# A change to a kernel

A Trainium2 kernel in raw Bass. Each change is traced through the code before it is run; then its result is given, and at the end why.

## The inputs

From the reference program:

~~~python
D_MODEL = 1024
BATCH = 1
SEQ = 1024
DEPTH = 1
CHUNK = 64
CONV_CH = D_MODEL // 2
CONV_WIDTH = 31
RET_HEADS = 8
RET_DV = (D_MODEL // 2) // RET_HEADS
RET_DK = RET_DV // 2
D_MIX = CONV_CH + RET_HEADS * RET_DV
N_MEM = 256
XATTN_HEADS = 4
XATTN_HEAD_DIM = D_MODEL // XATTN_HEADS
D_FF = 4 * D_MODEL
ROPE_BASE = 10000.0
EPS = 1e-6
IN_SPLITS = (CONV_CH, CONV_CH, RET_HEADS * RET_DK, RET_HEADS * RET_DK, RET_HEADS * RET_DV, RET_HEADS * RET_DV)
D_IN = sum(IN_SPLITS)
GRID_W = 64
CTX_LEN = 256
N_HEADS = 8
N_KV_HEADS = 2
HEAD_DIM = 64
GQA_GROUP = N_HEADS // N_KV_HEADS
ATT_WIDTH = N_HEADS * HEAD_DIM
KV_WIDTH = N_KV_HEADS * HEAD_DIM
CONV_WIDTH_2 = D_MODEL - ATT_WIDTH
CONV_GROUPS = 8
CONV_K = 3
WINDOW = 128
BLOCK = 128
ROPE_THETA = 10000.0
N_EXPERTS = 16
EC_CAPACITY_FACTOR = 2
D_EXPERT = 1024
IN_WIDTH = ATT_WIDTH + 2 * KV_WIDTH + 3 * CONV_WIDTH_2
_drawn_inputs = setup_inputs
def setup_inputs(seed=0):
    out = dict(first_inputs(seed))
    for name, value in second_inputs(seed + 1).items():
        if name != "x":
            out[name + "_2"] = value
    return out
def setup_inputs(seed=0):
    import zlib
    import numpy as np
    out = dict(_drawn_inputs(seed))
    spreads = {}
    factors = {'norm_mix_w': 2.868,
     'conv_b': 3.204,
     'conv_ln_w': 5.297,
     'conv_ln_b': 6.616,
     'ret_gn_w': 6.232,
     'norm_xattn_w': 8.0,
     'norm_mem_w': 8.0,
     'norm_mlp_w': 3.073,
     'ctx_2': 3.867,
     'b_ada_2': 4.615,
     'sink_2': 8.0,
     'g_ffn_2': 3.066}
    for name, (base, spread) in spreads.items():
        noise = np.random.default_rng([zlib.crc32(name.encode()), seed]).standard_normal(out[name].shape)
        drawn = base * np.exp(spread * noise) if base else spread * noise
        out[name] = __import__('jax').numpy.asarray(drawn.astype(out[name].dtype))
    for name, factor in factors.items():
        out[name] = (out[name] * factor).astype(out[name].dtype)
    return out
~~~

## The kernel

This version passes the check below. Parts that the changes do not touch are left out, as marked.

~~~python
from contextlib import ExitStack
import numpy as np
import concourse.bass as bass
from concourse import mybir
from concourse.alu_op_type import AluOpType as ALU
ACT = mybir.ActivationFunctionType
F32 = mybir.dt.float32
F32R = mybir.dt.float32r
BF16 = mybir.dt.bfloat16
I32 = mybir.dt.int32
U32 = mybir.dt.uint32
AX = mybir.AxisListType.X
P = 128
S = 1024
D = 1024
NT = S // P
# ... lines 17 to 29 left out
CTX = 256
# ... lines 31 to 48 left out
def shape_constants():
# ... lines 50 to 60 left out
    for n, f in enumerate((np.cos, np.sin)):
# ... lines 62 to 77 left out
def build(nc, x, mem, positions, norm_mix_w, w_in, conv_w, conv_b, conv_ln_w, conv_ln_b, ret_gn_w, w_out,
# ... lines 79 to 81 left out
    mod_d = nc.dram_tensor("mod_rows", (2, 6 * D), F32, kind="Internal").ap()
# ... lines 83 to 86 left out
    K = 1024
# ... lines 88 to 90 left out
    O_S = O_R + 80 * K + 512
    O_T = O_S + 7 * K + 256
    def at(name, shape, dt, off):
        return nc.alloc_sbuf_tensor_at(name, shape, dt, offset=off)
# ... lines 95 to 111 left out
    MKB = at("masks_bf16", [P, 2, P], BF16, o)
# ... lines 113 to 117 left out
    assert o <= O_T, (o, O_T)
# ... lines 119 to 122 left out
    U = at("conv_in", [P, 4, S + PADT], F32, O_R)
    YC = at("conv_out", [P, 4, S], F32, O_R + 16 * K + 512)
# ... lines 125 to 130 left out
    o = O_T
# ... lines 132 to 138 left out
    RMK = at("ret_mask", [P, HR * P], F32, O_T + 1088)
# ... lines 140 to 143 left out
    VEC = at("vector_rows", [37, 512], F32, O_T + 1088)
    C8 = at("c_rows", [16, P], F32, O_T + 32 * 2 + 512)
# ... lines 146 to 162 left out
    MX = at("mem_rows", [P, 2, D], F32, O_T)
# ... lines 164 to 173 left out
    PX = at("x_probs", [P, 2, 512], F32, O_T)
    PT = at("x_probs_T", [P, 2, 4, P], F32, O_T + 4 * K)
    UH = at("hidden_hi", [P, 4, S], F32R, O_R)
    UL = at("hidden_lo", [P, 4, S], F32R, O_R + 16 * K)
    UF = at("hidden_f32", [P, 2, 512], F32, O_T)
    ADR = at("ada_w", [P, 2, 2, 512], F32, O_R + 32 * K + 512)
    ADS = at("ada_sums", [P, 2, 2, 512], F32, O_R + 40 * K + 512)
    MODB = at("mod_out", [66, 2, 512], F32, O_T + 4 * K)
    GF = at("gain_row_final", [P, D], F32, O_T + 4 * K)
    JUNK = at("squares_row", [P, D], F32, O_T)
    GC = at("ctx_gain_row", [P, D], F32, O_R + 24 * K + 512)
    SHC = at("ctx_shift_row", [P, D], F32, O_R + 28 * K + 512)
    QR = at("rotated", [P, 2, 512], F32, O_T)
    RT2 = at("rotary_tmp", [P, 4, 256], F32, O_T + 4 * K)
    KS = at("w_k_parts", [P, 2, 512], F32R, O_T)
    QRT = at("w_q_rows", [P, NT, 512], F32, O_R + 32 * K + 512)
    KHH = at("w_k_hi_T", [P, 2, CTX + S], F32R, O_R + 48 * K + 512)
    KLO = at("w_k_lo_T", [P, 2, CTX + S], F32R, O_R + 58 * K + 512)
    QST = at("w_q_parts", [P, 2, 8, P], F32R, O_R)
    QSF = at("w_q_parts_f32", [P, 2, 8, P], F32, O_R)
    V2 = at("w_v", [P, 10, P], F32, O_R + 68 * K + 512)
    U2 = at("short_conv_in", [P, 4, S + 2], F32, O_R)
    C2 = at("short_conv_out", [P, 4, S], F32, O_R + 16 * K + 512)
    o = O_R + 73 * K + 512
    RLX = at("w_inverse_sums", [P, 4, 2, AD], F32, o); o += 2048
    M2 = at("w_max", [P, 64], F32, o); o += 256
    NM2 = at("w_minus_max", [P, 64], F32, o); o += 256
    L2 = at("w_sum", [P, 64], F32, o); o += 256
    ES2 = at("w_sink_exp", [P, 64], F32, o); o += 256
    RLT = at("w_inverse_sums_T", [P, 512], F32, o); o += 2048
    assert o <= O_S
    P2 = at("w_probs", [P, 2, 640], F32, O_T)
# ... lines 206 to 212 stand in the diff
    T1 = at("gated", [P, 2, 512], F32, O_T)
    HTR = at("router_in_T", [P, 2, 8, P], F32, O_R + 8 * K)
    o = O_R + 20 * K
    WR = at("router_w", [P, 8, NE], F32, o); o += 512
    RST = at("router_stats", [P, 4, 8], F32, o); o += 128
    REX = at("router_exp", [P, 2, NE], F32, o); o += 128
    SOT = at("slot_of_token", [P, NT, NE], F32, o); o += 512
    RSEL = at("token_and_gate", [P, NT, NE, 5], BF16, o); o += 1280
    IOTA = at("slot_numbers", [P, CAP], F32, o); o += 512
    GGS = at("chosen", [P, NE, 5], F32, o); o += 320
    TIDF = at("chosen_token", [P, NE], F32, o); o += 64
    GVT = at("chosen_gate", [P, NE], F32, o); o += 64
    assert o <= O_R + 23 * K + 512
    o = O_R + 28 * K
    AFFALL = at("affinity", [P, NT, 32], F32, o); o += 1024
    LST = at("affinity_lists", [P, 2 * P], F32, o)
    SOP = at("slot_parts", [P, 2, NT, NE], F32, o); o += 1024
    SRT = at("sorted_lists", [P, CAP], F32, o); o += 512
    MRG = at("other_list", [P, CAP], F32, o); o += 512
    GRST = at("gate_rest", [P, NT, NE], F32, O_R + 62 * K + 512)
    MSK = at("chosen_masks", [P, 2, NT, NE], BF16, o)
    BIT = at("merged_lists", [P, 2, CAP], F32, o); o += 1024
    assert o <= O_R + 32 * K
# ... lines 236 to 242 left out
    XTL = at("expert_rows_T_lo", [P, 8, P], F32R, O_T)
    EWH = [at(f"expert_w_hi{i}", [P, 4, D], F32R, a) for i, a in enumerate((O_RAW, O_R + 32 * K + 512, O_R + 64 * K + 512))]
# ... lines 245 to 255 left out
    PAIR = [nc.alloc_psum_tensor(f"banks{2 * i}{2 * i + 1}", [P, 1024], F32) for i in range(4)]
    BK = [PAIR[i // 2][:, 512 * (i % 2):512 * (i % 2 + 1)] for i in range(8)]
    with ExitStack() as stack:
        def sem(name):
            return stack.enter_context(nc.semaphore(name))
# ... lines 261 to 283 left out
        T_QK, T_V, T_G = plan(8, "d"), plan(8, "a"), plan(8, "a")
# ... lines 285 to 341 left out
        def split_hi(b, off=0, width=512, js=range(4)):
            for j in js:
# ... lines 344 to 350 left out
                nc.scalar.activation(WH[:, 2 * j:2 * j + 2, 0:width], raw[:, half, 2 * (j % 2):2 * (j % 2) + 2, 0:width],
                                     ACT.Copy).then_inc(w_hi, 1)
# ... lines 353 to 386 left out
        def gemm_features(b, n0, before=None, after=None, off=0):
# ... lines 388 to 404 left out
        def gemm_pair(b, n0, col, begins, ends, after=None):
# ... lines 406 to 426 left out
        def norm_rows(i, src, shift=None, gain=GAIN, dst=None):
            nc.vector.wait_ge(nm_sd, i + 1)
            dlink(nc.vector.reciprocal(RS[:, i:i + 1], SD[:, i:i + 1]))
            xn = XN[:, i % 2, :] if dst is None else dst
# ... lines 431 to 443 left out
                    k = 4 * hb + c
                    m = nc.tensor.transpose(BK[4 + q % banks][:, c * P:(c + 1) * P], (XN[:, i % 2, :] if src is None else src)[:, k * P:(k + 1) * P], IDN)
                m.then_inc(nm_tp, 1)
        def norm_hi(i, dst):
            for hb in range(2):
                q = 2 * i + hb
                nc.scalar.wait_ge(nm_tp, q + 1)
                nc.scalar.activation(dst[:, 4 * hb:4 * hb + 4, :], BK[4 + q % 4][:, :].rearrange("p (c n) -> p c n", c=4),
                                     ACT.Copy).then_inc(nm_hi, 1)
        def norm_lo(i, hi, dst):
            for hb in range(2):
                q = 2 * i + hb
                nc.vector.wait_ge(nm_hi, q + 1)
                nc.vector.tensor_tensor(dst[:, 4 * hb:4 * hb + 4, :],
                                        BK[4 + q % 4][:, :].rearrange("p (c n) -> p c n", c=4),
                                        hi[:, 4 * hb:4 * hb + 4, :], ALU.subtract).then_inc(nm_lo, 1)
        def query_rows(t):
            return QRT[:, (t + 4) % NT, :].rearrange("p (h f) -> p h f", f=AD)
        def query_parts(t, kv):
            hi, lo = (slice(0, AD), slice(AD, P)) if kv == 0 else (slice(AD, P), slice(0, AD))
            return QST[:, t % 2, 4 * kv:4 * kv + 4, hi], QST[:, t % 2, 4 * kv:4 * kv + 4, lo]
        def local_tiles(t):
            return list(range(max(t - 1, 0), min(t + 2, NT)))
# ... lines 467 to 476 stand in the diff
            return AH[:, :, tok(t)]
        def a_lo(t):
            return AL[:, :, tok(t)]
        def plain_stats(j, src, junk=JUNK):
            if j >= 1:
                nc.scalar.wait_ge(pl_sd, j)
            nc.scalar.activation(junk[:, :], src, ACT.Square, accum_out=SS[:, 44 + j:45 + j]).then_inc(pl_sq, 1)
            nc.scalar.wait_ge(pl_sq, j + 1)
            nc.scalar.activation(SD[:, 44 + j:45 + j], SS[:, 44 + j:45 + j], ACT.Sqrt, bias=EPSC[:, 0:1],
                                 scale=1.0 / D).then_inc(pl_sd, 1)
        def plain_rows(j, rows):
            nc.vector.wait_ge(pl_sd, j + 1)
            dlink(nc.vector.reciprocal(RS[:, 44 + j:45 + j], SD[:, 44 + j:45 + j]))
            nc.vector.scalar_tensor_tensor(out=rows, in0=rows, scalar=RS[:, 44 + j:45 + j], in1=GF[:, :],
                                           op0=ALU.mult, op1=ALU.mult).then_inc(pl_x, 1)
        def key_blocks(y):
            return 5 if 0 < y // 8 < 7 else 4
        def probs_at(n):
            return PAIR[2][:, n * P:(n + 1) * P] if n < FRONT else PAIR[2][:, 512 + (n - FRONT) * P:512 + (n - FRONT + 1) * P]
        def front_probs(y):
            act, g = nc.scalar, y // 4
            act.wait_ge(at_t, y + 1)
            if g >= 2:
                act.wait_ge(at_o, g - 1)
            act.activation(PT4[:, g % 2, 0:FRONT, y % 4, :], PAIR[2][:, 0:FRONT * P].rearrange("p (n q) -> p n q", n=FRONT),
                           ACT.Copy).then_inc(at_ca, 1)
        def back_probs(y):
# ... lines 504 to 507 left out
            dve.tensor_copy(PT4[:, g % 2, FRONT:n, y % 4, :],
                            PAIR[2][:, 512:512 + (n - FRONT) * P].rearrange("p (n q) -> p n q", n=n - FRONT)).then_inc(at_c, 1)
# ... lines 510 to 555 left out
        ret_s, ret_st, ret_y, ret_kv, ret_state = (sem(s) for s in ("ret_s", "ret_masked", "ret_y_sum", "ret_kv_sum", "ret_state_new"))
        ret_yg, ret_sq, ret_var, ret_sd, ret_yn, ret_ty, ret_hi, ret_lo = (
            sem(s) for s in ("ret_y_gated", "ret_sq", "ret_var", "ret_sd", "ret_yn", "ret_ty", "ret_hi", "ret_lo"))
        ret_gg, ret_in = sem("ret_gate_gained"), sem("ret_consts_in")
        ln_mean, ln_d, ln_sq, ln_var, ln_sd, ln_rstd, ln_yn, ln_silu, ln_hi, ln_lo = (
            sem("ln_" + s) for s in ("mean", "d", "sq", "var", "sd", "rstd", "yn", "silu", "hi", "lo"))
        x2_in = [sem(f"x_again{t}") for t in range(NT)]
        rows_in = sem("mem_and_ctx_rows_in")
        xa_s, xa_m, xa_e, xa_p, xa_t, xa_pt, xa_o, xa_hi, xa_lo = (
            sem("xa_" + s) for s in ("scores", "max_then_query_lo", "exp_then_query_hi", "probs", "probs_T_then_query_T",
                                     "copied_then_query_copied", "out", "hi", "lo"))
        qs_lo, qs_hi, qs_tp, qs_cp, QS0 = xa_m, xa_e, xa_t, xa_pt, 16
        u_sq, u_hi, u_lo = sem("hidden_squared"), sem("hidden_hi_made"), sem("hidden_lo_made")
        mod_in, gain_made = sem("mod_rows_in"), sem("gain_made")
        wr_in, gt2_in = sem("router_w_in"), sem("gate_row2_in")
        pl_sq, pl_sd, pl_x = sem("final_sum"), sem("final_rms"), sem("final_rows")
        x_saved = sem("x_saved")
        rt_tp, rt_cp, kz_zero = sem("rot_transposed"), sem("rot_copied"), sem("k_zeroed_then_slots")
        u2_pad, c2_n, c2_hi, c2_lo = sem("short_conv_pad_then_token_tiles"), sem("short_conv_ops_then_chosen"), sem("short_conv_hi"), sem("short_conv_lo")
        at_s, at_m, at_e, at_t, at_tb, at_c, at_ca, at_o = (
            sem("wa_" + s) for s in ("scores", "max", "exp", "probs_T_front", "probs_T_back", "copied_dve", "copied_act", "out_T"))
        FRONT = 3
        at_sx, at_es, at_rl, at_rt, at_rb, at_on, at_hi, at_lo = (
            sem("wa_" + s) for s in ("sink_sum", "sink_exp", "inverse", "inverse_T", "inverse_copied", "normed", "hi", "lo"))
# ... lines 580 to 586 stand in the diff
        xs_in, y_out = sem("expert_rows_in"), sem("expert_out_stored")
        ex_xl = sem("ex_rows_lo")
        W_SPLIT = 4 * (B_W2 + 2)
        POOL_LO = 3
        ex_xt, ex_xc, ex_sg, ex_he, ex_ht, ex_hc, ex_d, ex_y, ex_gv = (
            sem("ex_" + s) for s in ("rows_T", "rows_copied", "silu", "hidden", "hidden_T", "hidden_copied",
                                     "last_down", "out", "gate_col"))
        ex_u = sem("ex_last_up")
        LASTE = NE - 1
        def first_piece(e):
            return 8 + 12 * (e - 1)
        N15 = first_piece(LASTE)
        fin_out = sem("consts_then_final_out")
        BULK = [x_in[6], x_in[7], x_in[4], x_in[5], x_in[2], x_in[2], x_in[3], x_in[3]]
        BULK_COUNT = [32, 32, 272, 272, 304, 304, 304, 304]
        block = stack.enter_context(nc.Block())
        @block.sync
        def _(sp):
            for t in range(NT):
                sp.dma_start(X[:, t, :], x[0, tok(t), :]).then_inc(x_in[t], 16)
                if t == 0:
                    sp.dma_start(GAIN[:, :], norm_mix_w.partition_broadcast(P)).then_inc(cst_in, 16)
                    sp.dma_start(CST[:, CI:CI + P], consts[:, CI:CI + P]).then_inc(cst_in, 16)
# ... lines 610 to 686 left out
        def _(pool):
            def row(dst, src, s):
                nc.gpsimd.dma_start(dst, src.partition_broadcast(dst.shape[0])).then_inc(s, 16)
# ... lines 690 to 693 left out
            for n, v in enumerate((conv_b, conv_ln_w, conv_ln_b)):
# ... lines 695 to 698 left out
            row(SINK[:, :], sink_2[0], vec_in)
            for v in range(2):
                pool.dma_start(mod_d[v:v + 1, :], b_ada_2).then_inc(bias_in, 16)
# ... lines 702 to 708 left out
            row(GNW[:, :], ret_gn_w, ret_in)
# ... lines 710 to 739 left out
            row(GAIN[:, :], norm_xattn_w, gain_in)
# ... lines 741 to 745 left out
            row(GAIN[:, :], norm_mem_w, gain_in)
            pool.wait_ge(xa_lo, 16)
            row(GAIN[:, :], norm_mlp_w, gain_in)
            pool.wait_ge(nm_tp, 2 * N_B2)
            pool.wait_ge(bias_in, 32)
            def mod_store(f, i):
                pool.wait_ge(mod_made, 2 * (f - 1) + (i + 1))
                pool.sem_inc(pool_link, 1)
                pool.dma_start(mod_d[:, bass.ds(1024 * (f - 1) + 512 * i, 512)], MODB[64 * i:64 * i + 2, i, :],
# ... lines 755 to 767 left out
            ada_loads(1, first=True)
            with pool.Fori(2, NFB - 1) as f:
                ada_loads(f)
            mod_store(NFB - 2, 1)
            for n in range(2):
                pool.wait_ge(mod_out[n], 16 * (ADA_COLS // 2))
            row(GAIN[:, :], g_mix_2[0], mod_in)
            row(XN[:, 0, :], mod_d[0, D:2 * D], mod_in)
            row(SHIFT[:, :], mod_d[0, 0:D], mod_in)
            row(GF[:, :], norm_f_w, mod_in)
            pool.wait_ge(acc_ready, T_ML + 24 * NFB)
            pool.dma_start(CX[:, 0, :], ctx_2[0, tok(0), :]).then_inc(rows_in, 16)
            pool.dma_start(CX[:, 1, :], ctx_2[0, tok(1), :]).then_inc(rows_in, 16)
            row(GC[:, :], g_mix_2[0], rows_in)
            row(CSC[:, :], mod_d[1, D:2 * D], rows_in)
            row(SHC[:, :], mod_d[1, 0:D], rows_in)
            for t in range(NT):
                pool.wait_ge(pl_x, t + 1)
                pool.dma_start(xsave_d[tok(t), :], X[:, t, :]).then_inc(x_saved, 16)
            pool.wait_ge(x_saved, 16 * NT)
            pool.wait_ge(nm_xn, N_CTX)
            pool.memset(KLO[64:128, 0, :].bitcast(F32), 0.0).then_inc(kz_zero, 1)
            pool.memset(KLO[0:64, 1, :].bitcast(F32), 0.0).then_inc(kz_zero, 1)
            pool.wait_ge(kz_zero, 2)
# ... lines 792 to 800 stand in the diff
            row(SCT[:, :], mod_d[0, 4 * D:5 * D], mod_in)
            pool.wait_ge(at_lo, 8)
            for t in range(NT):
                pool.memset(RSEL[:, t, :, 0], float(P * t)).then_inc(u2_pad, 1)
            row(GAIN[:, :], g_ffn_2[0], mod_in)
            row(SHIFT[:, :], mod_d[0, 3 * D:4 * D], mod_in)
            for t in range(NT):
                pool.dma_start(X[:, t, :], xsave_d[tok(t), :]).then_inc(x2_in[t], 16)
            pool.dma_start(WR[:, :, :], w_router_2[0].rearrange("(k p) n -> p k n", p=P)).then_inc(wr_in, 16)
            for t in range(NT):
                pool.wait_ge(x3_new, t + 1)
                pool.dma_start(acc_d[tok(t), :], X[:, t, :]).then_inc(x3_out, 16)
                pool.wait_ge(nm_xn, N_EXP + t + 1)
                pool.dma_start(h2_d[tok(t), :], XN[:, t % 2, :]).then_inc(h2_out[t % 2], 16)
            row(GT2[:, :], mod_d[0, 5 * D:6 * D], gt2_in)
            pool.wait_ge(x3_out, 16 * NT)
            pool.wait_ge(rt_a, NT)
            aff = AFFALL[:, :, 0:NE]
            pool.tensor_copy(RSEL[:, :, :, 2], aff).then_inc(sel_r, 1)
            pool.wait_ge(sel_r, 3)
            pool.tensor_tensor(GRST[:, :, :], aff, RSEL[:, :, :, 2], ALU.subtract).then_inc(sel_r, 1)
            pool.wait_ge(sel_r, 4)
            pool.tensor_copy(RSEL[:, :, :, 3], GRST[:, :, :]).then_inc(sel_r, 1)
            pool.wait_ge(sel_r, 5)
            pool.tensor_tensor(RSEL[:, :, :, 4], GRST[:, :, :], RSEL[:, :, :, 3], ALU.subtract).then_inc(sel_r, 1)
            for n in range(POOL_LO):
                slot, c = n // 2, slice(2 * (n % 2), 2 * (n % 2) + 2)
                pool.wait_ge(w_hi, W_SPLIT + n + 1)
# ... lines 829 to 842 left out
            row(GF[:, :], g_final_2, gain_in)
# ... lines 844 to 857 left out
        def _(act):
# ... lines 859 to 888 left out
            for t in range(NT):
# ... lines 890 to 892 left out
                for h in range(HR):
                    c = slice(DV * h, DV * (h + 1))
                    i_ = act.activation(V[:, t, c], acc(T_V + t)[:, c], ACT.Copy, accum_out=VS[:, 0, h:h + 1])
                alink(i_)
                alink(act.activation(VS[:, 1, :], VS[:, 0, :], ACT.Copy, scale=-1.0 / DV))
# ... lines 898 to 904 left out
            def ret_copy(t):
# ... lines 906 to 910 left out
                act.activation(QKT[:, :, :], BK[4][:, :].rearrange("p (g n) -> p g n", g=4), ACT.Copy)
                for g in range(2):
                    for r in range(4):
                        i_ = act.activation(QBD[:, g, r, :], BK[4][:, g * P:(g + 1) * P], ACT.Copy, scale=RGQ[:, 2 + r:3 + r])
                i_.then_inc(ret_k, 1)
            def ret_hi_copy(t):
                act.wait_ge(ret_ty, t + 1)
                act.activation(AH[:, 4:8, tok(t)], back_bank(t)[:, :].rearrange("p (c n) -> p c n", c=4), ACT.Copy).then_inc(ret_hi, 1)
# ... lines 919 to 926 left out
            def ln_out(h):
# ... lines 928 to 933 left out
                act.activation(half(CH, h), half(SQ, h), ACT.Copy).then_inc(ln_hi, 1)
# ... lines 935 to 959 left out
            def query_copy(qb, m, n):
                h, c = m // 4, m % 4
                act.wait_ge(acc_ready, n + 1)
                act.activation(QT[:, 4 * qb + c, h * 512:(h + 1) * 512], acc(n), ACT.Copy).then_inc(acc_act, 1)
# ... lines 964 to 969 left out
            for kb in range(2):
                for c in range(4):
# ... lines 972 to 975 left out
                    act.activation(KX[:, 4 * kb + c, :], acc(n)[:, 0:MEM], ACT.Copy).then_inc(acc_act, 1)
            for vb in range(2):
                for m in range(2):
# ... lines 979 to 982 left out
                    act.activation(VX[:, m, 512 * vb:512 * (vb + 1)], acc(n), ACT.Copy).then_inc(acc_act, 1)
# ... lines 984 to 987 left out
            for u in range(16 + 2):
# ... lines 989 to 996 left out
                if 1 <= u <= 16:
# ... lines 998 to 1001 left out
                    act.activation(PT[:, w % 2, :, :], BK[6 + w % 2].rearrange("p (c n) -> p c n", c=4), ACT.Copy).then_inc(xa_pt, 1)
                if u >= 2:
# ... lines 1004 to 1006 left out
                    act.activation(AH[:, 4 * hp:4 * hp + 4, tok(t)], BK[w % 4].rearrange("p (c n) -> p c n", c=4),
                                   ACT.Copy).then_inc(xa_hi, 1)
            residual_act(B_XO, T_XO, N_MLP)
            def hidden_hi(m, f):
                h, c = m // 4, m % 4
                act.wait_ge(u_sq, f * 8 + m + 1)
                act.activation(UH[:, c, h * 512:(h + 1) * 512], UF[:, m % 2, :], ACT.Copy).then_inc(u_hi, 1)
# ... lines 1014 to 1023 left out
            def mod_copy(f, i, first=False):
# ... lines 1025 to 1028 left out
                act.activation(MODB[rows, i, :], BK[6 + i][rows, :], ACT.Copy).then_inc(mod_made, 1)
# ... lines 1030 to 1056 left out
            def key_copy(j):
# ... lines 1058 to 1061 left out
                ps = BK[4 + j % 4]
                i_ = tok(key_slot(j))
                act.activation(KHH[:, :, i_], ps[:, 0:2 * P].rearrange("p (v n) -> p v n", v=2), ACT.Copy)
                act.activation(KLO[0:64, 0, i_], ps[0:64, 2 * P:3 * P], ACT.Copy)
                act.activation(KLO[64:128, 1, i_], ps[64:128, 2 * P:3 * P], ACT.Copy).then_inc(rt_cp, 1)
# ... lines 1067 to 1071 left out
            for m in range(8):
# ... lines 1073 to 1078 left out
                act.activation(U2[:, c, 1 + h * 512:1 + (h + 1) * 512], acc(T_CG + m), ACT.Copy).then_inc(acc_act, 1)
                if m < 2:
                    key_copy(8 + m)
            def query_hi(t):
                act.wait_ge(acc_dve, freed(T_Q2 + t)[1])
                if t >= 2:
                    act.wait_ge(qs_tp, QS0 + 2 * (t - 1))
                for kv in range(2):
                    i_ = act.activation(query_parts(t, kv)[0], query_rows(t)[:, 4 * kv:4 * kv + 4, :], ACT.Copy)
                i_.then_inc(qs_hi, 1)
            def query_copy2(t, kv, bank):
                act.wait_ge(qs_tp, QS0 + 2 * t + kv + 1)
                act.activation((AL if kv else AH)[:, 0:4, tok(t)], BK[bank].rearrange("p (c n) -> p c n", c=4),
                               ACT.Copy).then_inc(qs_cp, 1)
            def conv_hi(h):
                act.wait_ge(acc_dve, freed(T_BG + 5 + 2 * h)[1])
                act.activation(AH[:, 4:8, 512 * h:512 * (h + 1)], C2[:, :, 512 * h:512 * (h + 1)], ACT.Copy).then_inc(c2_hi, 1)
# ... lines 1096 to 1101 left out
            for t in range(2):
                for kv in range(2):
                    query_copy2(t, kv, 4 + 2 * t + kv)
            conv_hi(0)
            act.wait_ge(acc_ready, T_BG + 8)
            conv_hi(1)
            for v in range(64 + 16):
                if v == 2:
                    act.wait_ge(c2_lo, 2)
                if v in (4, 6, 8, 10):
                    split_hi(B_W2, js=((v - 4) // 2,))
                if v % 8 == 5 and v < 48:
                    query_hi(v // 8 + 2)
                if v % 8 in (1, 3) and 9 <= v < 57:
                    t = v // 8 - 1
                    query_copy2(t + 2, v % 8 // 2, 6 + (t + 1) % 2)
                if 3 <= v <= 66:
                    front_probs(v - 3)
                if 1 <= v <= 64:
                    x = v - 1
                    t, h = x // 8, x % 8
                    w = 640 if 0 < t < 7 else 512
                    act.wait_ge(at_m, x + 1)
                    if x >= 3:
# ... lines 1126 to 1136 stand in the diff
                if v >= 12 and (v - 12) % 8 == 0 and v < 64 + 12:
                    t = (v - 12) // 8
                    act.wait_ge(at_rt, t + 1)
                    if t >= 1:
                        act.wait_ge(at_on, t)
                    act.activation(RLT[:, :], BK[6 + (t + 1) % 2][:, :], ACT.Copy).then_inc(at_rb, 1)
                if v >= 16 and (v - 16) % 8 == 0 and v < 64 + 16:
                    t = (v - 16) // 8
                    act.wait_ge(at_on, t + 1)
                    act.activation(AH[:, 0:4, tok(t)], OTN[:, :].rearrange("p (c n) -> p c n", c=4), ACT.Copy).then_inc(at_hi, 1)
            split_hi(B_W2 + 1)
            def router_exp(t):
                act.wait_ge(rt_m, t + 1)
                act.activation(REX[:, t % 2, :], BK[6 + t % 2][:, 0:NE], ACT.Exp, bias=RST[:, 0, t:t + 1],
                               accum_out=RST[:, 1, t:t + 1]).then_inc(rt_e, 1)
            def h2_copy(t):
                for hb in range(2):
                    q = 2 * (N_EXP + t) + hb
                    act.wait_ge(nm_tp, q + 1)
                    if t >= 2 and hb == 0:
                        act.wait_ge(rt_r, t - 1)
                    act.activation(HTR[:, t % 2, 4 * hb:4 * hb + 4, :], BK[4 + q % 2].rearrange("p (c n) -> p c n", c=4),
                                   ACT.Copy).then_inc(nm_hi, 1)
# ... lines 1160 to 1171 left out
            def w_piece_hi(n, slot, j, ring, e):
# ... lines 1173 to 1176 left out
                act.activation(EWH[ring][:, 2 * j:2 * j + 2, :], EW[slot][:, 2 * j:2 * j + 2, :], ACT.Copy).then_inc(w_hi, 1)
            def expert_rows_hi(e):
                act.wait_ge(ex_xt, e + 1)
                act.activation(XTH[:, :, :], PAIR[3][:, :].rearrange("p (c n) -> p c n", c=8), ACT.Copy).then_inc(ex_xc, 1)
            def expert_silu(e, gate_end):
# ... lines 1182 to 1184 left out
                act.activation(SG[:, :], PAIR[0][:, :], ACT.Silu).then_inc(ex_sg, 1)
            def expert_hidden_hi(e):
                act.wait_ge(ex_ht, e + 1)
                act.activation(HTH[:, :, :], PAIR[3][:, :].rearrange("p (c n) -> p c n", c=8), ACT.Copy).then_inc(ex_hc, 1)
# ... lines 1189 to 1244 left out
            for half in range(2):
                act.wait_ge(ex_ht, LASTE + half + 1)
                act.activation(HTH[:, 4 * half:4 * half + 4, :], BK[6 + half].rearrange("p (c n) -> p c n", c=4),
                               ACT.Copy).then_inc(ex_hc, 1)
# ... lines 1249 to 1254 left out
        def _(dve):
# ... lines 1256 to 1272 left out
            dve.tensor_copy(MKB[:, :, :], CST[:, CM:CM + 2 * P].rearrange("p (a n) -> p a n", a=2)).then_inc(vt_sb, 1)
            def angles():
# ... lines 1275 to 1281 left out
                for n, (turn, back) in enumerate(((0.25, np.pi / 2), (0.0, 0.0))):
# ... lines 1283 to 1308 left out
            def conv_tap(c, halves):
                j = taps_done[c][halves[0]]
                lo, n = 512 * halves[0], 512 * len(halves)
                src, dst = U[:, c, j + lo:j + lo + n], YC[:, c, lo:lo + n]
                w = VT[:, c, j:j + 1]
                if j == 0:
                    i1 = max(i for i, (cc, part, h) in enumerate(CONV_ORDER) if cc == c and part == "a" and h in halves)
                    dve.wait_ge(acc_dve, freed(T_C + i1)[1])
                    i_ = dve.tensor_scalar(dst, src, w, VT[:, c, 31:32], ALU.mult, ALU.add)
                else:
                    dve.wait_ge(conv_n, max(last_tap[c][h] for h in halves))
                    i_ = dve.scalar_tensor_tensor(out=dst, in0=src, scalar=w, in1=dst, op0=ALU.mult, op1=ALU.add)
# ... lines 1321 to 1326 left out
            def conv_taps(n, channels):
                for _ in range(n):
                    left = [c for c in channels if taps_done[c][0] < TAPS]
                    conv_tap(min(left, key=lambda c_: (c_ == taps_n[1], taps_done[c_][0])), (0, 1))
# ... lines 1331 to 1334 left out
            def rope(t):
                dve.wait_ge(acc_ready, T_QK + t + 1)
                ps = acc(T_QK + t)[:, :].rearrange("p (h a f) -> p h a f", a=2, f=16)
# ... lines 1338 to 1342 left out
                dve.tensor_tensor(tmp[0], ps[:, :, 0, :], co, ALU.mult)
                dve.tensor_tensor(tmp[1], ps[:, :, 1, :], si, ALU.mult)
                dve.tensor_tensor(tmp[2], ps[:, :, 0, :], si, ALU.mult)
                dlink(dve.tensor_tensor(tmp[3], ps[:, :, 1, :], co, ALU.mult))
# ... lines 1347 to 1457 left out
            for u in range(16 + 3):
                if u < 16:
                    dve.wait_ge(xa_s, u + 1)
                    ps = BK[4 + u % 2].rearrange("p (h n) -> p h n", h=2)
                    dlink(dve.tensor_reduce(XM[:, u, :], ps, AX, ALU.max))
# ... lines 1463 to 1526 left out
            def two_norms(t):
                if t == 0:
                    dve.wait_ge(mod_in, 64)
# ... lines 1530 to 1548 left out
            def rotate(src, dst, heads, t):
# ... lines 1550 to 1556 left out
                dve.tensor_tensor(dst[:, :, 0, :], tmp[0], tmp[1], ALU.subtract)
                return dve.tensor_tensor(dst[:, :, 1, :], tmp[2], tmp[3], ALU.add)
# ... lines 1559 to 1587 left out
            def query_lo(t):
                dve.wait_ge(qs_hi, QS0 + t + 1)
                for kv in range(2):
                    hi, lo = query_parts(t, kv)
                    i_ = dve.tensor_tensor(lo, query_rows(t)[:, 4 * kv:4 * kv + 4, :], hi, ALU.subtract)
# ... lines 1593 to 1600 left out
            for m in range(2):
                norm_rows(N_CTX + m, CX[:, m, :], shift=SHC, gain=GC, dst=CX[:, m, :])
# ... lines 1603 to 1640 left out
            for m in range(8):
                if m == 3:
                    split_lo(B_I2 + 4)
                c, h = pair_part(m)
                cs = C2[:, c, h * 512:(h + 1) * 512]
                dve.wait_ge(acc_ready, T_BG + m + 1)
                dve.tensor_tensor(cs, cs, acc(T_BG + m), ALU.mult).then_inc(acc_dve, 1)
                if m in (1, 2):
                    query_lo(m - 1)
                if m == 6:
                    conv_lo(0)
            for v in range(64 + 17):
                if v == 2:
                    conv_lo(1)
                if v in (5, 7, 9, 11):
                    split_lo(B_W2, js=((v - 5) // 2,))
                if v % 8 == 6 and v < 48:
                    query_lo(v // 8 + 2)
                if 3 <= v <= 66:
                    back_probs(v - 3)
                if v < 64:
                    t, h = v // 8, v % 8
                    dve.wait_ge(at_s, v + 1)
# ... lines 1664 to 1674 stand in the diff
                if v >= 9 and (v - 9) % 8 == 0 and v < 64 + 9:
                    t = (v - 9) // 8
                    dve.wait_ge(at_es, t + 1)
                    ls = L2[:, 8 * t:8 * t + 8]
                    dlink(dve.tensor_tensor(ls, ls, ES2[:, 8 * t:8 * t + 8], ALU.add))
                    dlink(dve.reciprocal(ls, ls))
                    if t >= 1:
                        dve.wait_ge(at_rt, t)
                    dve.tensor_copy(RLX[:, :, :, :], ls.rearrange("p (c a) -> p c a", a=2).unsqueeze(3).to_broadcast([P, 4, 2, AD])
                                    ).then_inc(at_rl, 1)
                if v >= 15 and (v - 15) % 8 == 0 and v < 64 + 15:
                    t = (v - 15) // 8
                    dve.wait_ge(at_rb, t + 1)
                    dve.wait_ge(at_o, 2 * t + 2)
                    dve.tensor_tensor(OTN[:, :], BK[6 + t % 2][:, :], RLT[:, :], ALU.mult).then_inc(at_on, 1)
                if v >= 17 and (v - 17) % 8 == 0 and v < 64 + 17:
                    t = (v - 17) // 8
                    dve.wait_ge(at_hi, t + 1)
                    dve.tensor_tensor(AL[:, 0:4, tok(t)], OTN[:, :].rearrange("p (c n) -> p c n", c=4), AH[:, 0:4, tok(t)],
                                      ALU.subtract).then_inc(at_lo, 1)
            dve.memset(ONEB[:, :], 1.0)
            dve.tensor_scalar(TRI[:, :], CST[:, CM + P:CM + 2 * P], 0.0, None, ALU.is_lt).then_inc(sel_c, 1)
            dve.wait_ge(mod_in, 64 + 64)
            dve.scalar_tensor_tensor(out=GAIN[:, :], in0=SCT[:, :], scalar=1.0, in1=GAIN[:, :], op0=ALU.add,
# ... lines 1699 to 1708 left out
            for half in range(2):
# ... lines 1710 to 1714 left out
                for t in range(NT + (4 if half else 0)):
                    if t < NT:
# ... lines 1717 to 1723 left out
                        dve.tensor_tensor(tmp, acc(n), GT1[:, 512 * half:512 * (half + 1)], ALU.mult).then_inc(acc_dve, 1)
# ... lines 1725 to 1746 left out
            for n, dist in enumerate((64, 32, 16, 8, 4, 2, 1)):
# ... lines 1748 to 1784 left out
            def expert_rows_lo(e):
                dve.wait_ge(ex_xc, e + 1)
                dve.tensor_tensor(XTL[:, :, :], PAIR[3][:, :].rearrange("p (c n) -> p c n", c=8), XTH[:, :, :],
                                  ALU.subtract).then_inc(ex_xl, 1)
            def expert_hidden(e, up_end):
# ... lines 1790 to 1793 left out
                dve.tensor_tensor(HE[:, :], SG[:, :], PAIR[1][:, :], ALU.mult).then_inc(ex_he, 1)
            def expert_hidden_lo(e):
                dve.wait_ge(ex_hc, e + 1)
                dve.tensor_tensor(HTL[:, :, :], PAIR[3][:, :].rearrange("p (c n) -> p c n", c=8), HTH[:, :, :],
                                  ALU.subtract).then_inc(ex_hl, 1)
            def expert_y(e1, down_end, first=False):
# ... lines 1800 to 1805 left out
                dve.scalar_tensor_tensor(out=YE[:, :], in0=PAIR[2][:, :], scalar=GVC[:, 0:1], in1=GT2[:, :], op0=ALU.mult,
# ... lines 1807 to 1872 left out
            def last_hidden(half):
                c = slice(512 * half, 512 * (half + 1))
                dve.wait_ge(ex_u, half + 1)
                dve.tensor_tensor(HE[:, c], SG[:, c], PAIR[1][:, c], ALU.mult).then_inc(ex_he, 1)
# ... lines 1877 to 1889 left out
            def last_rows(half):
                cols = slice(512 * half, 512 * (half + 1))
                dve.wait_ge(ex_d, half + 1)
                dlink(dve.scalar_tensor_tensor(out=YE[:, cols], in0=PAIR[2][:, cols], scalar=GVC[:, 0:1], in1=GT2[:, cols],
# ... lines 1894 to 1906 left out
        def _(pe):
# ... lines 1908 to 1915 left out
            for i, (c, part, h) in enumerate(CONV_ORDER):
# ... lines 1917 to 1956 left out
            def ret_keys(t):
# ... lines 1958 to 1960 left out
                for g in range(2):
                    m = pe.matmul(BK[0][:, 256 * g:256 * (g + 1)], KZ[:, t % 2, g * P:(g + 1) * P], V[:, t, 256 * g:256 * (g + 1)],
                                  start=(g == 0), stop=(g == 1), skip_group_check=True)
                m.then_inc(ret_kv, 1)
            def ret_sum(t):
                if t >= 1:
# ... lines 1967 to 1970 left out
                    for g in range(2):
                        pe.matmul(BK[7][:, 256 * g:256 * (g + 1)], QX[:, t % 2, g, :], STATE[:, g, :], start=(g == 0), stop=False,
                                  skip_group_check=True)
                pe.wait_ge(ret_st, t + 1)
                for h in range(HR):
                    m = pe.matmul(BK[7][:, DV * h:DV * (h + 1)], ST[:, h, :], V[:, t, DV * h:DV * (h + 1)],
                                  start=(t == 0 and h == 0), stop=(h == HR - 1), skip_group_check=True)
# ... lines 1978 to 2167 left out
            def query_transpose(t, kv, bank):
                pe.wait_ge(qs_lo, QS0 + t + 1)
                for n in range(4):
                    m = pe.transpose(BK[bank][:, n * P:(n + 1) * P], QSF[:, t % 2, 4 * kv + n, :], IDN)
                m.then_inc(qs_tp, 1)
            def first_queries2(m):
                if m == 1:
                    pe.wait_ge(rt_cp, 10)
                    for t in range(2):
                        for kv in range(2):
                            query_transpose(t, kv, 4 + 2 * t + kv)
            gemm_pair(B_I2 + 4, T_BG + 4, 0, True, True, after=first_queries2)
            pe.wait_ge(acc_dve, freed(T_BG + 7)[1])
            pe.wait_ge(qs_cp, QS0 + 4)
            pe.wait_ge(kz_zero, 2)
            for v in range(64 + 12):
                if v % 8 in (0, 2) and 8 <= v < 51:
                    t, kv = (v - 8) // 8, (v - 8) % 8 // 2
                    if t >= 1:
                        pe.wait_ge(at_on, t)
                    if kv == 1:
                        pe.wait_ge(qs_cp, QS0 + 2 * (t + 2) + 1)
                    query_transpose(t + 2, kv, 6 + (t + 1) % 2)
                if 3 <= v <= 66:
                    y = v - 3
                    pe.wait_ge(at_e, y + 1)
                    if y >= 1:
                        pe.wait_ge(at_ca, y)
                    for n in range(FRONT):
                        m = pe.transpose(probs_at(n), probs_of(y)[:, n * P:(n + 1) * P], IDN)
                    m.then_inc(at_t, 1)
                    if y >= 1:
                        pe.wait_ge(at_c, y)
                    for n in range(FRONT, key_blocks(y)):
                        m = pe.transpose(probs_at(n), probs_of(y)[:, n * P:(n + 1) * P], IDN)
                    m.then_inc(at_tb, 1)
                if v < 64:
                    t, h = v // 8, v % 8
                    if v >= 2:
                        pe.wait_ge(at_e, v - 1)
                    if t >= 2 and h == 0:
                        pe.wait_ge(qs_cp, QS0 + 2 * t + 2)
                    ps = PAIR[v % 2]
                    kv = h // 4
                    q = (AL if kv else AH)[:, h % 4, tok(t)]
# ... lines 2213 to 2223 stand in the diff
                            m = pe.matmul(ps[:, first + P * i:first + P * (i + 1)], IDB[:, :], MKB[:, int(near[i] > t), :], start=False,
                                          stop=True, skip_group_check=True)
                    m.then_inc(at_s, 1)
                if v >= 11 and (v - 11) % 8 == 0 and v < 64 + 11:
                    t = (v - 11) // 8
                    pe.wait_ge(at_rl, t + 1)
                    if t >= 1:
                        pe.wait_ge(at_on, t)
                    if t + 2 < NT:
                        pe.wait_ge(qs_cp, QS0 + 2 * t + 6)
                    for n in range(4):
                        m = pe.transpose(BK[6 + (t + 1) % 2][:, n * P:(n + 1) * P], RLX[:, n, :, :].rearrange("p a f -> p (a f)"), IDN)
                    m.then_inc(at_rt, 1)
                if 7 <= v <= 70:
                    g, part = (v - 7) // 4, (v - 7) % 4
                    t, kv = g // 2, g % 2
                    if part == 0:
                        pe.wait_ge(at_c, 4 * g + 4)
                        pe.wait_ge(at_ca, 4 * g + 4)
                        if kv == 0 and t >= 1:
                            pe.wait_ge(at_rb, t)
                        if kv == 0 and t >= 2:
                            pe.wait_ge(at_on, t - 1)
                    keys = [2 + kt for kt in local_tiles(t)] + [0, 1]
                    more = len(keys) - 4
                    for n in range(part + more * (part > 0), part + more + 1):
                        for par in range(2):
                            m = pe.matmul(BK[6 + t % 2][64 * par:64 * par + 64, 256 * kv:256 * kv + 256],
                                          V2[:, keys[n], 64 * kv:64 * kv + 64], PT4[:, g % 2, n, par:4:2, :], start=(n == 0),
                                          stop=(n == len(keys) - 1), skip_group_check=True)
# ... lines 2254 to 2289 left out
            for t in range(NT):
                pe.matmul(slots[:, 1, :, :], ONEB[:, :], MSK[:, 0, t, :].unsqueeze(1).to_broadcast([P, NT, NE]),
                          start=False, stop=False, skip_group_check=True)
            for t in range(NT - 1):
                for a in range(2):
                    pe.matmul(slots[:, a, t + 1:NT, :], ONEB[:, :], MSK[:, a, t, :].unsqueeze(1).to_broadcast([P, NT - 1 - t, NE]),
                              start=False, stop=False, skip_group_check=True)
# ... lines 2297 to 2313 left out
            def rows_T(e):
                pe.wait_ge(xs_in, 16 * e + 16)
                for k in range(8):
                    m = pe.transpose(PAIR[3][:, k * P:(k + 1) * P], XS[:, k * P:(k + 1) * P], IDN)
                m.then_inc(ex_xt, 1)
            def split_product(pair, slot, rings, n, xh=XTH, xl=XTL):
                for k in range(8):
# ... lines 2321 to 2323 left out
                    for half in range(2):
                        c = slice(512 * half, 512 * (half + 1))
                        m = mm3(PAIR[pair][:, c], xh[:, k, :], xl[:, k, :], EWH[ring][:, k % 4, c], EWL[w][:, k % 4, c], k == 0, k == 7)
                    if k % 2 == 1:
                        m.then_inc(ex_p, 1)
            def hidden_T(e, copies):
                pe.wait_ge(ex_he, e + 1)
                pe.wait_ge(ex_xl, copies)
                for k in range(8):
                    m = pe.transpose(PAIR[3][:, k * P:(k + 1) * P], HE[:, k * P:(k + 1) * P], IDN)
# ... lines 2334 to 2376 left out
            for half in range(2):
                c = slice(512 * half, 512 * (half + 1))
                for k in range(8):
# ... lines 2380 to 2382 left out
                    m = mm3(PAIR[1][:, c], XTH[:, k, :], XTL[:, k, :], EWH[ring][:, k % 4, c], EWL[2 + k // 4][:, k % 4, c], k == 0, k == 7)
# ... lines 2384 to 2386 left out
            for half in range(2):
                pe.wait_ge(ex_he, LASTE + half + 1)
                for k in range(4 * half, 4 * half + 4):
                    m = pe.transpose(PAIR[3][:, k * P:(k + 1) * P], HE[:, k * P:(k + 1) * P], IDN)
# ... lines 2391 to 2418 left out
~~~

## The check

Each version is built for the chip and then run in the instruction-level simulator with its race detector on. The run must end, and the outputs must be finite and agree with the reference within bounds. A version can fail by a data race, a semaphore race, a deadlock, NaN or inf, wrong values, a read of memory that it has not written, or a refusal by the build. The simulator fills memory that was never written with NaN and refuses most reads of bytes that still belong to an earlier tile.

## Change 1, to the kernel above

~~~diff
--- before.py
+++ after.py
@@ -206,7 +206,6 @@
     P3 = at("w_probs_third", [P, 640], F32, O_R + 29 * K)
     PB = [P2[:, 0, :], P2[:, 1, :], P3[:, :]]
     OTN = at("w_out_T", [P, 512], F32, O_T + 5 * K)
-    MK3 = at("masks_beside", [P, 3, P], BF16, O_T + 7 * K)
     PT4 = at("w_probs_T", [P, 2, 5, 4, P], F32, O_R + 8 * K)
     GT1 = at("gate_row1", [P, D], F32, O_R)
     SCT = at("scale_row", [P, D], F32, O_R + 4 * K)
@@ -467,10 +466,6 @@
         def scores_of(x):
             first = 512 - P * len(local_tiles(x // 8))
             return PAIR[x % 2][:, first:512 + CTX]
-        def local_scores(x):
-            return PAIR[x % 2][:, 512 - P * len(local_tiles(x // 8)):512]
-        def masks_of(x):
-            return MK3[:, 0:len(local_tiles(x // 8)), :].rearrange("p a n -> p (a n)")
         def key_slot(j):
             return 2 + j if j < NT else j - NT
         def a_hi(t):
@@ -580,7 +575,6 @@
         h2_out, x3_out = [sem("h2_out0"), sem("h2_out1")], sem("x3_out")
         x3_new, rt_r, rt_m, rt_e, rt_a, rt_at = (
             sem("router_" + s) for s in ("x", "sum", "max", "exp", "aff", "aff_T"))
-        at_mk, at_mka, at_mkd, SEEDED = sem("wa_masks_made"), sem("wa_masks_by_act"), sem("wa_masks_by_dve"), 10
         tk, tk_tp, tk_out = sem("smallest_chosen"), sem("smallest_chosen_T"), sem("chosen_out")
         sel_c, sel_r, sel_m, sel_p, oh_made, oh_done = vt_sb, trig, c_silu, kz_zero, conv_n, c2_n
         ew_in, ex_p, ex_hl = x_in[:6], sem("expert_w_pieces_used"), sem("ex_hidden_lo")
@@ -792,9 +786,6 @@
             pool.wait_ge(acc_ready, T_KV + 10)
             pool.memset(U2[:, :, 0:S + 2:S + 1], 0.0).then_inc(u2_pad, 1)
             pool.wait_ge(c2_lo, 2)
-            pool.memset(MK3[:, 1, :], 0.0)
-            pool.tensor_copy(MK3[:, 0:3:2, :], MKB[:, :, :]).then_inc(at_mk, 1)
-            pool.wait_ge(at_mk, 1)
             pool.memset(AFFALL[:, :, :], -1.0).then_inc(u2_pad, 1)
             pool.wait_ge(qs_tp, QS0 + 2 * NT)
             row(GT1[:, :], mod_d[0, 2 * D:3 * D], mod_in)
@@ -1126,11 +1117,6 @@
                         act.wait_ge(at_tb, x - 2)
                     act.activation(probs_of(x)[:, 0:w], scores_of(x), ACT.Exp, bias=NM2[:, x:x + 1], scale=AD ** -0.5,
                                    accum_out=L2[:, x:x + 1]).then_inc(at_e, 1)
-                    if x % 2 == 0 and SEEDED <= x + 2 < 64:
-                        if x + 2 == SEEDED:
-                            act.wait_ge(at_mk, 1)
-                        act.wait_ge(at_e, x + 1)
-                        act.activation(local_scores(x + 2), masks_of(x + 2), ACT.Copy).then_inc(at_mka, 1)
                     if h == 7:
                         act.wait_ge(at_sx, t + 1)
                         act.activation(ES2[:, 8 * t:8 * t + 8], ES2[:, 8 * t:8 * t + 8], ACT.Exp).then_inc(at_es, 1)
@@ -1664,11 +1650,6 @@
                     dlink(dve.tensor_reduce(M2[:, v:v + 1], scores_of(v), AX, ALU.max))
                     dve.tensor_scalar(NM2[:, v:v + 1], M2[:, v:v + 1], -AD ** -0.5, NSINK[:, h:h + 1], ALU.mult,
                                       ALU.min).then_inc(at_m, 1)
-                    if v % 2 == 0 and SEEDED <= v + 1 < 64:
-                        if v + 1 == SEEDED + 1:
-                            dve.wait_ge(at_mk, 1)
-                        dve.wait_ge(at_e, v)
-                        dve.tensor_copy(local_scores(v + 1), masks_of(v + 1)).then_inc(at_mkd, 1)
                     if h == 7:
                         dve.wait_ge(at_m, v + 1)
                         dve.tensor_tensor(ES2[:, 8 * t:8 * t + 8], NM2[:, 8 * t:8 * t + 8], SINK[:, :], ALU.add).then_inc(at_sx, 1)
@@ -2213,11 +2194,8 @@
                     near = local_tiles(t)
                     first = 512 - P * len(near)
                     for dst, key, n in ((512, 0, CTX), (first, CTX + P * near[0], P * len(near))):
-                        seeded = v >= SEEDED and dst < 512
-                        beside = [i for i, kt in enumerate(near) if kt != t and dst < 512 and not seeded]
-                        if seeded:
-                            pe.wait_ge(at_mkd if v % 2 else at_mka, (v - SEEDED) // 2 + 1)
-                        pe.matmul(ps[:, dst:dst + n], q, KHH[:, kv, key:key + n], start=not seeded, stop=False, skip_group_check=True)
+                        beside = [i for i, kt in enumerate(near) if kt != t and dst < 512]
+                        pe.matmul(ps[:, dst:dst + n], q, KHH[:, kv, key:key + n], start=True, stop=False, skip_group_check=True)
                         m = pe.matmul(ps[:, dst:dst + n], q, KLO[:, kv, key:key + n], start=False, stop=not beside,
                                       skip_group_check=True)
                         for i in beside:
~~~

### Trace

1. Hunks in order.
   - Allocation: MK3 (bf16, 768 bytes at O_T+7K) goes.
   - Helpers: `local_scores` and `masks_of` go.
   - Semaphores: at_mk, at_mka, at_mkd and the constant SEEDED=10 go.
   - Pool: the memset and copy into MK3 and the wait on at_mk go.
   - ACT: the copy of masks into PAIR[0] for even x+2 from 10 to 62 goes, with waits on at_mk and at_e.
   - DVE: the copy into PAIR[1] for odd v+1 from 11 to 63 goes, with waits on at_mk and at_e.
   - PE: the wait on at_mka/at_mkd goes, the first local product always has `start=True`, and `beside` is built for every v.

2. Do the values stay the same? A middle trip is v=20: t=2, h=4, near=[1,2,3], first=128. The first group is dst=512, n=256: KHH with start=True, KLO with stop, no `beside` because `dst < 512` is false. The second is dst=128, n=384: KHH with start=True, KLO, then i=0 adds MKB[:,0,:] at columns 128..255 and i=2 adds MKB[:,1,:] at 384..511. The old seed was MK3[0:3] = MKB[0], zero, MKB[1] over the same columns. The product of IDB with MKB[:,a,:] gives out[m,n]=MKB[m,n], if IDB is the identity, as the name and its use for v<10 say. The additions match.

3. Edge trips. At t=0 near=[0,1], first=256, beside=[1], mask MKB[1]; this path already ran for v<10. At t=7 near=[6,7], first=256, beside=[0], `int(6 > 7)`=0, so MKB[0] lands at 256..383; the old seed gave MK3[0] there and zero at 384..511. Same result. Rounding changes only the order of adding; unmasked cells have zero added.

4. Does `start=True` clear something still needed? The Trainium skill's PSUM page says first_mm clears the bits of the whole 2 KiB bank over the written quadrants. The context group fills columns 512..767, the pair's second bank; the local group fills first..511, the first bank. One start per bank per v. The mask products come after it with start=False on columns whose bits KHH has just set, so they add. Old contents of the bank no longer matter, since no seed is left to preserve.

5. Which increment announces the scores? `m.then_inc(at_s, 1)` sits on the last m. For every t `beside` has at least one member, so m is the last mask product, and matmuls complete in program order by the TensorE page. The at_s count stays one per v, 64 in all.

6. Did the removed seed wait protect PAIR[v%2] from being overwritten while read? PE at v keeps `pe.wait_ge(at_e, v - 1)` for v>=2. At v=10 that is 9, so exps x=0..8 have completed, including x=8, the last reader of PAIR[0]. ACT issued exp 8 only after `act.wait_ge(at_m, x + 1)`, and at_m is incremented after the dlinked reduce. Both readers are closed. At v=63 the wait is 62, exps 0..61 are done, and x=61 used PAIR[1]. Closed.

7. Bank conflicts: the only writer of PAIR[0] and PAIR[1] in this loop is now PE. The DVE reduce at v waits on at_s v+1, and ACT follows at_m. The ACT and DVE writes that needed extra ordering are gone.

8. DVE's removed `dve.wait_ge(at_e, v)` at even v from 10 up: did L2 depend on it? At v=17, t=1, DVE reads L2[:,8:16], written by exps 8..15. DVE has waited on at_s 18, which PE posts after waiting at_e 16, hence exps 0..15 completed. At v=65, t=7 there is no at_s wait; `dve.wait_ge(at_es, t + 1)` is 8, posted by the ACT activation issued after exp 63 on ACT. Is completion of exp 63 proven there? back_probs(62) has run on at most probs 62. The old seed waits ended at v=62, covering at_e 62 only, so this case never rested on the removed lines. ACT is a strict FIFO and the ordering through at_es is untouched.

9. ACT's removed `act.wait_ge(at_e, x + 1)`: does a later ACT instruction read what the exp wrote? Front probabilities read PAIR[2], not the SBUF probs; ES2 goes through at_sx; RLT and OTN go through at_rt, at_rb and at_on. Reuse of a probs buffer is held by `act.wait_ge(at_tb, x - 2)`: at x=10 that is 8, so y=7, the last user of PB[1], has been transposed. Closed.

10. PE at odd v formerly learned of DVE progress through at_mkd. Banks 6 and 7 have other waits: query_transpose has `at_on, t` and qs_cp; the RLX transposes have at_on and qs_cp; the output products have at_rb and at_on. At v=16 the query transposes write bank 6 and wait at_on 1, the reader of tile 0's output there. PAIR[2] has at_ca and at_c. None used the seed semaphores.

11. In this loop PE now reads MKB and IDB until v=63 instead of 9. Who could overwrite them? MKB lies in the constant area bounded by `assert o <= O_T`; P2, OTN at O_T and RSEL, AFFALL and GT1 in O_R are elsewhere. MKB is written before the loop by a DVE copy. IDB's allocation is in a left-out line, but it was read by PE at v<10. DVE's ONEB and TRI writes come after its v loop, past at_s 64, so even an overlay would be ordered.

12. Pool: the AFFALL memset covers O_R+28K..29K, inside C2 (16.5K..32.5K). `pool.wait_ge(c2_lo, 2)` stays and covers the last C2 readers; PT4 ends at 28K and P3 begins at 29K. Without MK3 nothing needs the at_mk wait. u2_pad keeps its increments in the same order. GT1 still waits for qs_tp QS0+16.

13. Deadlock: waits were removed, and each removed increment had only the removed waits on it in the printed lines. No count on a remaining semaphore moves. The operands, bf16 IDB against bf16 MKB into fp32 PSUM, are the ones already issued for v<10.

14. Nothing found fails. The riskiest access is PE's start=True write into PAIR[v%2] without the seed wait; `pe.wait_ge(at_e, v - 1)` closes it. The second risk is the longer life of MKB, with no printed write over it inside the loop. The forecast is a pass, at some extra TensorE work.

Verdict before the run: it passes the check (chance of passing: 95 in 100).

### Result

The version passed the check. It also gave the right result on a Trainium2 chip.

## Why change 1 passed

A near version was refused by the build:

~~~text
ValueError: I-727 (InstTensorCopy): outs[0], tensor 'banks01', is in PSUM, which the Pool engine (nc.gpsimd) cannot read or write, and the compiler refuses it. Issue this instruction on nc.vector or nc.scalar, or give it a tensor in SBUF
  line 2411, in kernel: build(nc, **args, out=out)
  line 686, in build: @block.gpsimd
  line 805, in _: pool.tensor_copy(local_scores(v), masks_of(v)).then_inc(at_mkp, 1)
~~~

From that version to this one (the hunks that bear on the fault; 2 others are left out):

~~~diff
--- before.py
+++ after.py
@@ -468,8 +467,4 @@
             first = 512 - P * len(local_tiles(x // 8))
             return PAIR[x % 2][:, first:512 + CTX]
-        def local_scores(x):
-            return PAIR[x % 2][:, 512 - P * len(local_tiles(x // 8)):512]
-        def masks_of(x):
-            return MK3[:, 0:len(local_tiles(x // 8)), :].rearrange("p a n -> p (a n)")
         def key_slot(j):
             return 2 + j if j < NT else j - NT
@@ -793,15 +787,8 @@
             pool.memset(U2[:, :, 0:S + 2:S + 1], 0.0).then_inc(u2_pad, 1)
             pool.wait_ge(c2_lo, 2)
-            pool.memset(MK3[:, 1, :], 0.0)
-            pool.tensor_copy(MK3[:, 0:3:2, :], MKB[:, :, :]).then_inc(at_mk, 1)
-            pool.wait_ge(at_mk, 1)
             pool.memset(AFFALL[:, :, :], -1.0).then_inc(u2_pad, 1)
-            for v in range(SEEDED, 64):
-                if v == 54:
-                    pool.wait_ge(qs_tp, QS0 + 2 * NT)
-                    row(GT1[:, :], mod_d[0, 2 * D:3 * D], mod_in)
-                    row(SCT[:, :], mod_d[0, 4 * D:5 * D], mod_in)
-                pool.wait_ge(at_e, v - 1)
-                pool.tensor_copy(local_scores(v), masks_of(v)).then_inc(at_mkp, 1)
+            pool.wait_ge(qs_tp, QS0 + 2 * NT)
+            row(GT1[:, :], mod_d[0, 2 * D:3 * D], mod_in)
+            row(SCT[:, :], mod_d[0, 4 * D:5 * D], mod_in)
             pool.wait_ge(at_lo, 8)
             for t in range(NT):
@@ -2208,9 +2195,6 @@
                     first = 512 - P * len(near)
                     for dst, key, n in ((512, 0, CTX), (first, CTX + P * near[0], P * len(near))):
-                        seeded = v >= SEEDED and dst < 512
-                        beside = [i for i, kt in enumerate(near) if kt != t and dst < 512 and not seeded]
-                        if seeded:
-                            pe.wait_ge(at_mkp, v - SEEDED + 1)
-                        pe.matmul(ps[:, dst:dst + n], q, KHH[:, kv, key:key + n], start=not seeded, stop=False, skip_group_check=True)
+                        beside = [i for i, kt in enumerate(near) if kt != t and dst < 512]
+                        pe.matmul(ps[:, dst:dst + n], q, KHH[:, kv, key:key + n], start=True, stop=False, skip_group_check=True)
                         m = pe.matmul(ps[:, dst:dst + n], q, KLO[:, kv, key:key + n], start=False, stop=not beside,
                                       skip_group_check=True)
~~~

The easiest place to break was PE's first local product. With the seed copies gone, `start=True` must open the local group at every v, and `beside` must add the masks at every v. The printed lines do both: `beside = [i for i, kt in enumerate(near) if kt != t and dst < 512]`, then products of `IDB` with `MKB` at `start=False`. The Trainium skill's PSUM page says such a first matmul clears the bank's bits and overwrites, so the old scores do not add in. Reuse of `PAIR[v % 2]` is held by `pe.wait_ge(at_e, v - 1)`: at v=10 the exps 0 to 8 are done, the last of them the reader of `PAIR[0]`.

The near version kept the seed and gave it to Pool: `pool.tensor_copy(local_scores(v), masks_of(v)).then_inc(at_mkp, 1)`. `local_scores` returns a slice of `PAIR`, which is PSUM, and the build refused I-727 because outs[0] is 'banks01', the tensor of `PAIR[0]`. At SEEDED=10 the first such copy goes there. The rule comes from the message, and the PSUM page agrees that GpSimd has no PSUM access. In the passing version the masks reach PSUM only through matmuls, which TensorE may write, and Pool's printed writes here go to SBUF.

The trace in hindsight. Steps 2 to 4 decided it: equal mask columns for v=20, t=0 and t=7, and one `start=True` per bank per v. Step 6 closed the overwrite with `pe.wait_ge(at_e, v - 1)`.

The result settles the doubts of steps 8 and 9 for the race detector: the sum of exp 63 and the probs buffers needed none of the removed waits. The chip run adds a right result, though not a proof of every ordering. Step 8 leaned on ACT's queue order for exp 63, and the change does not touch that case. Step 9 rested on the left-out body of `probs_of`, and steps 2, 11 and 13 on the left-out allocation and fill of `IDB`.

To carry over. When a PSUM seed by another engine is replaced by matmul additions, check that the first product now starts the group, that the added products cover the same columns, and that a remaining wait still orders the bank's last readers before that start. If the seed is moved instead, check that the new engine can reach PSUM; Pool cannot.
